# A change to a kernel

A Trainium2 kernel in Tile. Each change is traced through the code before it is run; then its result is given, and at the end why.

## The inputs

From the reference program:

~~~python
D_MODEL = 1024
BATCH = 1
SEQ = 128
DEPTH = 2
DEC_BATCH = 1
DEC_SEQ = 512
PAST_LEN = 128
GRID_W = 64
N_EVEN = (DEPTH + 1) // 2
N_ODD = DEPTH // 2
D_FF = 2816
N_MOD = 9
A_HEADS = 4
A_DK = 128
A_DV = 128
A_W = A_HEADS * A_DK
B_HEADS = 4
B_DK = 64
B_DV = 128
B_QK = B_HEADS * B_DK
B_V = B_HEADS * B_DV
GATE_RANK = 16
GLA_TAU = 16.0
CHUNK = 64
AB_SPLIT = (A_W, A_W, A_W, A_W, A_W, B_QK, B_QK, B_V, B_V, GATE_RANK, GATE_RANK)
AB_IN = sum(AB_SPLIT)
AB_OUT = A_W + B_V
C_HEADS = 16
C_KV_HEADS = 4
C_GROUPS = C_HEADS // C_KV_HEADS
C_HEAD_DIM = 64
C_Q = C_HEADS * C_HEAD_DIM
C_KV = C_KV_HEADS * C_HEAD_DIM
C_SPLIT = (C_Q, C_KV, C_KV)
C_IN = C_Q + 2 * C_KV
WINDOW = 128
BLOCK = 128
ROPE_AXIS_DIM = C_HEAD_DIM // 2
ROPE_FREQS = ROPE_AXIS_DIM // 2
ROPE_BASE = 10000.0
ALPHA = (2.0 * DEPTH) ** 0.25
BETA = (8.0 * DEPTH) ** -0.25
LN_EPS = 1e-5
RMS_EPS = 1e-6
NEG_BIG = -1e30
kernel_name = "hybrid_hgrn2_gla_swa_prefix_dit_step"
~~~

The reference program's inputs, by name, type and shape:

~~~text
x_prompt: float32 [1, 128, 1024]
x_sample: float32 [1, 512, 1024]
state_hgrn: float32 [1, 1, 2, 4, 128, 128]
state_gla: float32 [1, 1, 2, 4, 64, 128]
cache_k: float32 [1, 1, 128, 4, 64]
cache_v: float32 [1, 1, 128, 4, 64]
c: float32 [1, 1024]
c_ctx: float32 [1024]
w_mod: float32 [2, 1024, 9216]
b_mod: float32 [2, 9216]
ln_g: float32 [2, 3, 1024]
ln_b: float32 [2, 3, 1024]
ffn_w1: float32 [2, 2, 1024, 2816]
ffn_w3: float32 [2, 2, 1024, 2816]
ffn_w2: float32 [2, 2, 2816, 1024]
w_in_ab: float32 [1, 1024, 4128]
hgrn_lb: float32 [2, 2, 512]
gla_gate_up: float32 [1, 2, 16, 256]
gla_gate_b: float32 [1, 2, 256]
norm_a: float32 [1, 128]
norm_b: float32 [1, 128]
w_out_ab: float32 [1, 1024, 1024]
w_qkv_c: float32 [1, 1024, 1536]
sink_c: float32 [1, 16]
w_out_c: float32 [1, 1024, 1024]
~~~

## The kernel

This version passes the check below. Parts that the changes do not touch are left out, as marked.

~~~python
import math
from contextlib import ExitStack, nullcontext
import numpy as np
import concourse.bass as bass
import concourse.tile as tile
from concourse import mybir
from concourse._compat import with_exitstack
F32 = mybir.dt.float32
F32R = mybir.dt.float32r
BF16 = mybir.dt.bfloat16
U8 = mybir.dt.uint8
AF = mybir.ActivationFunctionType
ALU = mybir.AluOpType
AX = mybir.AxisListType
P = 128
D = 1024
KT = D // P
NTT = 5
NTOK = NTT * P
FF = 2816
FT = FF // P
ALPHA = 4.0 ** 0.25
LN_EPS = 1e-5
RMS_EPS = 1e-6
DOWN = {1: (0, 1), 3: (2,), 4: (3, 4), 6: (5, 6), 8: (7, 8), 10: (9, 10)}
DOWN_DIRECT = {4: (0, 1, 2, 3), 9: (4, 5, 6, 7, 8), 10: (9, 10)}
PLAIN = 2
HALF = NTOK // 2
NCH = NTOK // 64
@with_exitstack
def tile_backbone(ctx, tc, A):
    nc = tc.nc
    PS = bass.MemoryType.PSUM
    const = ctx.enter_context(tc.tile_pool(name="const", bufs=1))
    xp = ctx.enter_context(tc.tile_pool(name="xp", bufs=1))
    hp = ctx.enter_context(tc.tile_pool(name="hp", bufs=1))
    gp = ctx.enter_context(tc.tile_pool(name="gp", bufs=1))
    lnp = ctx.enter_context(tc.tile_pool(name="lnp", bufs=2))
    rawp = ctx.enter_context(tc.tile_pool(name="rawp", bufs=2))
    wp = ctx.enter_context(tc.tile_pool(name="wp", bufs=4))
    sm = ctx.enter_context(tc.tile_pool(name="sm", bufs=4))
    pst = ctx.enter_context(tc.tile_pool(name="pst", bufs=2, space=PS))
    def cload(name, shape, src, dt=F32):
        t = const.tile(shape, dt, name=name)
        nc.gpsimd.dma_start(t, src)
        return t
    self32 = lnp.tile([4, 2, P], F32, tag="hf", name="self32")
    nc.sync.dma_start(self32, A["sel"])
    ident = cload("ident", [P, P], A["ident"])
    x = [xp.tile([P, D], F32, name=f"x{t}") for t in range(NTT)]
    sel = const.tile([4, 2, P], F32R, name="sel")
    nc.scalar.copy(sel, self32)
    mhalf = const.tile([P, 8], F32, name="mhalf")
# ... lines 54 to 56 left out
    modc = [const.tile([P, 2, 72], F32, name=f"modc{l}") for l in range(2)]
    state = {}
    def after_pow(on=True):
        return tc.issue_after(state["pow"]) if on and "pow" in state else nullcontext()
    def pow_mhalf(dst, src, n):
        state["pow"] = nc.gpsimd.tensor_tensor(dst, src, mhalf[:, 0:n], op=ALU.pow).ins
    def split(raw, dst):
        nc.scalar.copy(dst[:, 0], raw)
        nc.vector.tensor_tensor(dst[:, 1], raw, dst[:, 0].bitcast(F32), op=ALU.subtract)
    def wunit(src, pool=None):
        raw = rawp.tile([P, D], F32, tag="raw", name="raw")
        nc.sync.dma_start(raw, src)
        w = (pool or wp).tile([P, 2, D], F32R, tag="w", name="w")
        split(raw, w)
        return w
    def mm3(out, lhi, llo, rhi, rlo, start, stop, **kw):
        nc.tensor.matmul(out, lhi, rhi, start=start, stop=False, **kw)
        nc.tensor.matmul(out, lhi, rlo, start=False, stop=False, **kw)
        nc.tensor.matmul(out, llo, rhi, start=False, stop=stop, **kw)
    hcur = {}
    def new_h():
        hcur["h"] = hp.tile([P, 2, KT, NTOK], F32R, tag="h", name="h")
    def mod_dot(l, ch, raw, cb, mp, vs=(0, 1)):
        for v in vs:
            j = mp.tile([P, D], BF16, tag="junk", name="junk")
            nc.vector.scalar_tensor_tensor(j, raw, 1.0, cb[v], op0=ALU.mult, op1=ALU.mult,
                                           accum_out=modc[l][:, v, ch:ch + 1])
    def mod_chunk(l, ch, cb, mp):
        raw = lnp.tile([P, D], F32, tag="hf", name="mraw")
        with after_pow():
            nc.sync.dma_start(raw, A["wmod"][l, ch])
        mod_dot(l, ch, raw, cb, mp)
    def mod_part_done(l, part):
        sl = slice(part * 8, part * 8 + 8)
        for v in range(2):
            nc.vector.tensor_tensor(modc[l][:, v, sl], modc[l][:, v, sl], bmod[:, l, sl], op=ALU.add)
    def gate_tile(l, part, half, pool=None):
        g = gp.tile([P, 2, D], F32, tag="gate", name="gate")
        gs = sm.tile([P, 8, 2, 2], F32R, tag="gs", name="gs", bufs=1)
# ... lines 96 to 99 left out
        for q in range(2):
            if pool is None:
                row = lnp.tile([4, 512], F32R, tag="hf", name="grow")
            else:
                row = pool.tile([4, 512], F32R, tag="junk", name="grow")
            pt = pst.tile([4, 512], F32, tag="t", name="gpt")
# ... lines 106 to 109 left out
            for v in range(2):
                ps = pst.tile([P, 512], F32, tag="t", name="gps")
# ... lines 112 to 114 left out
    abc = [const.tile([P, 2, 2, KT], F32, name=f"abc{i}") for i in range(2)]
    def affine_cols(i, l, part_shift, part_scale, ln):
        ab = abc[i]
        for v in range(2):
            s = modc[l][:, v, part_scale * 8:part_scale * 8 + 8]
            sh = modc[l][:, v, part_shift * 8:part_shift * 8 + 8]
            gcol, bcol = lncol[:, 0, ln], lncol[:, 1, ln]
            nc.vector.scalar_tensor_tensor(ab[:, v, 0], s, 1.0, gcol, op0=ALU.add, op1=ALU.mult)
            nc.vector.scalar_tensor_tensor(ab[:, v, 1], s, 1.0, bcol, op0=ALU.add, op1=ALU.mult)
            nc.vector.tensor_tensor(ab[:, v, 1], ab[:, v, 1], sh, op=ALU.add)
        return ab
    def to_hidden(t, src, ab, quarters=(0, 1)):
        v = 1 if t == 4 else 0
        h = hcur["h"]
        sl = slice(t * P, (t + 1) * P)
        hf = lnp.tile([P, KT, P], F32, tag="hf", name="hf")
        for q in quarters:
            ps = pst.tile([P, 4, P], F32, tag="t", name="trps")
# ... lines 133 to 146 left out
    def ln_rows(ln, pool, tag, bufs):
        rows = []
        for i in range(2):
            t = pool.tile([P, D], F32, tag=tag, name="lnbc", bufs=bufs)
            nc.gpsimd.dma_start(t, A["lnrow"][ln, i].unsqueeze(0).to_broadcast([P, D]))
            rows.append(t)
        return rows
    stats = {}
    def half_stats(t, dh):
        if t not in stats:
            stats[t] = sm.tile([P, 2, 6], F32, tag=f"bst{t}", name=f"bst{t}", bufs=1)
        nc.vector.bn_stats(stats[t][:, dh], x[t][:, dh * 512:(dh + 1) * 512])
    def layer_norm(t, ab, rows=None, out=None, hidden=True):
        xt = x[t]
        mv = sm.tile([P, 2], F32, tag="mv", name="mv")
        ve = sm.tile([P, 1], F32, tag="ve", name="ve")
# ... lines 163 to 165 left out
        else:
            nm = sm.tile([P, 1], F32, tag="nmr", name="nmr")
            j = rows[2].tile([P, D], BF16, tag="junk", name="junk")
# ... lines 169 to 171 left out
            j = rows[2].tile([P, D], BF16, tag="junk", name="junk")
            nc.scalar.activation(j, xt, AF.Square, bias=nm, accum_out=mv[:, 1:2])
            nc.vector.tensor_scalar(ve, mv[:, 1:2], 1.0 / D, LN_EPS, op0=ALU.mult, op1=ALU.add)
        rs = sm.tile([P, 1], F32, tag="rs", name="rs")
        pow_mhalf(rs, ve, 1)
        if out is None:
            nm = sm.tile([P, 1], F32, tag="nmr", name="nmr")
# ... lines 179 to 197 left out
    def ln_affine(ln):
        rows = {}
        def one(i, t):
            if i not in rows:
                rows[i] = lnp.tile([P, D], F32, tag="hf", name="lnbc")
                nc.sync.dma_start(rows[i], A["lnrow"][ln, i].unsqueeze(0).to_broadcast([P, D]))
            for h in range(2):
                sl = slice(h * 512, h * 512 + 512)
                nc.vector.tensor_tensor(x[t][:, sl], x[t][:, sl], rows[i][:, sl], op=(ALU.mult, ALU.add)[i])
        return [lambda i=i, t=t: one(i, t) for i in range(2) for t in range(NTT)]
    def fold(t, dh, ps, gate, first, last, eng=None):
        sl = slice(dh * 512, dh * 512 + 512)
        v = 1 if t == 4 else 0
        tmp = sm.tile([P, 512], F32, tag="ftmp", name="ftmp", bufs=2)
        state["dve"] = nc.vector.tensor_tensor(tmp, ps, gate[:, v, sl], op=ALU.mult).ins
        if first:
            nc.vector.scalar_tensor_tensor(x[t][:, sl], x[t][:, sl], ALPHA, tmp, op0=ALU.mult, op1=ALU.add)
        else:
            (eng or nc.vector).tensor_tensor(x[t][:, sl], x[t][:, sl], tmp, op=ALU.add)
        if last:
            half_stats(t, dh)
    def start(cp, gq, psu, raws, product):
        early = {(0, 4): 0, (1, 1): 1, (1, 2): 2}
        crow = lnp.tile([4, D], F32, tag="hf", name="crow")
        nc.sync.dma_start(crow, A["crow"])
        cc = sm.tile([P, KT, 2], F32, tag="cc", name="cc", bufs=1)
        nc.scalar.dma_start(cc, A["ccol"])
        flat = [wp.tile([P, 2, D], F32R, tag="w", name="wst").rearrange("p a b -> p (a b)") for _ in range(4)]
        flat += [gq.tile([P, 2 * 2 * NTOK], F32R, tag="g", name="gst")[:, :2 * D] for _ in range(4)]
# ... lines 227 to 241 left out
        for v in range(2):
            t = cp.tile([P, D], F32, tag="cb", name="cb", bufs=2)
            for q in range(2):
                ps = psu.tile([P, 512], F32, tag="u", name="cbps")
# ... lines 246 to 251 left out
        for q in range(2):
            ps = psu.tile([P, 512], F32, tag="u", name="mps")
# ... lines 254 to 259 left out
            row = lnp.tile([2, 512], F32, tag="hf", name="mrow")
            nc.scalar.copy(row, ps[0:2])
            pt = pst.tile([P, 4, 2], F32, tag="t", name="mpt")
# ... lines 263 to 276 left out
    lbr = const.tile([P, 2, 2, 4], F32, name="lbr")
    nc.gpsimd.dma_start(lbr, A["hgrn_lb"])
    lb = const.tile([P, 2, 2, 4], F32, name="lb")
    mx = sm.tile([P, 2, 4], F32, tag="lbm", name="lbm")
# ... lines 281 to 288 left out
    def ffn_direct(li, gate_spec, fillers, nxt, ln):
        with ExitStack() as c2:
            rawp2 = c2.enter_context(tc.tile_pool(name="rawp2", bufs=2))
            gq = c2.enter_context(tc.tile_pool(name="gq", bufs=6))
            et = c2.enter_context(tc.tile_pool(name="et", bufs=2))
            cp = c2.enter_context(tc.tile_pool(name="cp", bufs=1))
            psu = c2.enter_context(tc.tile_pool(name="psu", bufs=6, space=PS))
            cb = []
            for v in range(2 if li > 0 else 0):
                t = cp.tile([P, D], F32, tag="cb", name="cb", bufs=2)
# ... lines 299 to 304 left out
            def rawtile(src):
                count["raw"] += 1
                t = (rawp if count["raw"] % 4 in (1, 2) else rawp2).tile([P, D], F32, tag="raw", name="raw")
                nc.sync.dma_start(t, src)
                return t
            def first_raws(j):
                for i in range(2):
                    first[i, j] = rawtile(A["w13"][li, 0, i, j])
            def wsplit(raw, home=None):
                if home is None:
                    w = wp.tile([P, 2, D], F32R, tag="w", name="w")
                else:
                    w = home.tile([P, 2, 2, NTOK], F32R, tag="g", name="gw").rearrange("p a b c -> p (a b c)")
                    w = w[:, :2 * D].rearrange("p (a b) -> p a b", a=2)
                split(raw, w)
                return w
            NP = FT // 2
# ... lines 322 to 325 left out
            def step(n):
                at["n"] += n
                with tc.issue_after(state["dve"]):
                    while todo and (ntodo - len(todo)) * (3 * NP - 4 - late) < ntodo * at["n"]:
                        todo.pop(0)(cb, cp)
            def up(p, gt):
                ws, banks = {}, {}
                h = hcur["h"]
                def unit(i, j):
                    if (i, j) not in ws:
                        ws[i, j] = wsplit(first[i, j] if (p, li) == (0, 0) else rawtile(A["w13"][li, p, i, j]))
                    return ws[i, j]
                def part(g, i, j):
                    w = unit(i, j)
                    for m in range(2):
                        if j == 0:
                            banks[g, i, m] = psu.tile([P, 512], F32, tag="u", name="aps")
                        for k in range(4):
                            o = m * 512 + k * P
                            r = h[:, :, 4 * j + k, g * HALF:(g + 1) * HALF]
                            mm3(banks[g, i, m][:, :HALF], w[:, 0, o:o + P], w[:, 1, o:o + P], r[:, 0], r[:, 1],
                                j + k == 0, j == 1 and k == 3)
# ... lines 348 to 366 left out
                for n, (g, i) in enumerate(order):
                    for j in range(1 if n < early else 0, 2):
                        part(g, i, j)
                    v = et.tile([P, HALF], F32, tag="s", name="s")
# ... lines 371 to 378 left out
            def mms(bank, w, g, t, start, stop):
                for i in range(2):
                    o = i * 512
                    mm3(bank, g[:, 0, i, t * P:(t + 1) * P], g[:, 1, i, t * P:(t + 1) * P],
                        w[:, 0, o:o + 512], w[:, 1, o:o + 512], start and i == 0, stop and i == 1)
            def down(pairs, gs):
                n = len(pairs)
                for dh in range(2):
                    banks = [psu.tile([P, 512], F32, tag="u", name="bps") for _ in range(NTT)]
# ... lines 388 to 396 left out
            def down_last(pairs, gs):
# ... lines 398 to 404 left out
                for t in range(NTT):
                    for dh in range(2):
                        bank = psu.tile([P, 512], F32, tag="u", name="bps")
# ... lines 408 to 414 left out
            def product(n):
                if n == 0:
                    gts[0] = gq.tile([P, 2, 2, NTOK], F32R, tag="g", name="g")
                    ups[0] = up(0, gts[0])
                next(ups[0])
            if li == 0:
                cb = start(cp, gq, psu, first_raws, product)
            for p in range(NP):
                if p not in gts:
                    gts[p] = gq.tile([P, 2, 2, NTOK], F32R, tag="g", name="g")
# ... lines 425 to 435 left out
    def ffn_last(li, gate_spec, ln, outs):
        with ExitStack() as c2:
            rawp2 = c2.enter_context(tc.tile_pool(name="rawp2", bufs=2))
            tq = c2.enter_context(tc.tile_pool(name="tq", bufs=1))
            gq = c2.enter_context(tc.tile_pool(name="gq", bufs=2))
            et = c2.enter_context(tc.tile_pool(name="et", bufs=1))
            cp = c2.enter_context(tc.tile_pool(name="cp", bufs=1))
            psu = c2.enter_context(tc.tile_pool(name="psu", bufs=6, space=PS))
            count = {"raw": 0}
            def rawtile(src):
                count["raw"] += 1
                t = (rawp if count["raw"] % 4 in (1, 2) else rawp2).tile([P, D], F32, tag="raw", name="raw")
                nc.sync.dma_start(t, src)
                return t
            h = hcur["h"]
            tt = tq.tile([P, 6 * 4 * HALF], F32R, tag="t", name="tt").rearrange("p (j a k n) -> p j a k n", j=3, a=2, k=4)
            R = {"B11": h[:, :, 0:4, 0:HALF], "B21": h[:, :, 4:8, 0:HALF], "B22": h[:, :, 4:8, HALF:],
                 "T1": h[:, :, 0:4, HALF:], "T2": tt[:, 0], "T3": tt[:, 1], "T4": tt[:, 2]}
            def wsplit(raw):
                w = wp.tile([P, 2, D], F32R, tag="w", name="w")
                split(raw, w)
                return w
            def temp(tag="m"):
                return et.tile([P, HALF], F32, tag=tag, name=tag, bufs=4 if tag == "m" else 2)
# ... lines 460 to 463 left out
                    def terms(eng, a, *rest):
                        dst = temp()
                        for op, b in rest:
                            ins = eng.tensor_tensor(dst, a, b, op=op).ins
                            a = dst
                        return dst, ins
                    def fin(name, raw, eng):
                        hi = R[name][:, 0, k]
                        nc.scalar.copy(hi, raw)
                        eng.tensor_tensor(R[name][:, 1, k], raw, hi.bitcast(F32), op=sub)
# ... lines 474 to 482 left out
            def gsplit(gt, v, fi, j):
                sl = slice(j * HALF, (j + 1) * HALF)
                hi = gt[:, 0, fi, sl]
                nc.scalar.copy(hi, v)
                state["dve"] = nc.vector.tensor_tensor(gt[:, 1, fi, sl], v, hi.bitcast(F32), op=ALU.subtract).ins
            def plain(p, gt, extra):
# ... lines 489 to 493 left out
                def part(g, i, j):
                    w = ws[i, j]
                    for m in range(2):
                        if j == 0:
                            banks[g, i, m] = psu.tile([P, 512], F32, tag="u", name="aps")
                        for k in range(4):
                            o = m * 512 + k * P
                            r = h[:, :, 4 * j + k, g * HALF:(g + 1) * HALF]
                            mm3(banks[g, i, m][:, :HALF], w[:, 0, o:o + P], w[:, 1, o:o + P], r[:, 0], r[:, 1],
                                j + k == 0, j == 1 and k == 3)
# ... lines 504 to 514 left out
            def pair(p, gt, lead):
# ... lines 516 to 518 left out
                X, Y, Z = {}, {}, {}
                def comb(dst, a, b, op):
                    (nc.vector if lead else nc.gpsimd).tensor_tensor(dst, a, b, op=op)
                def prods(banks, w, name, start):
                    for m in range(2):
                        if start:
                            banks[m] = psu.tile([P, 512], F32, tag="u", name="aps")
                        r = R[name]
                        for k in range(4):
                            o = m * 512 + k * P
                            mm3(banks[m][:, :HALF], w[:, 0, o:o + P], w[:, 1, o:o + P], r[:, 0, k], r[:, 1, k],
                                start and k == 0, k == 3, skip_group_check=True)
                def add(dst, a, b, op=ALU.add):
                    nc.vector.tensor_tensor(dst, a, b, op=op)
                def hidden(a, b, i, j):
                    add(a, a, b, ALU.mult)
                    gsplit(gt, a, i, j)
                def m1_done():
                    for m in range(2):
                        nc.scalar.copy(m1[m], X[m][:, :HALF])
                def m5_done():
                    for m in range(2):
                        add(wv[m], m1[m], Z[m][:, :HALF])
                def c11():
                    v = temp("s")
                    nc.scalar.activation(v, X[0][:, :HALF], AF.Silu)
                    hidden(v, X[1][:, :HALF], 0, 0)
                def m6_done():
                    for m in range(2):
                        add(u2[m], Y[m][:, :HALF], m1[m])
                def summed(v, banks, i, j):
                    for m in range(2):
                        add(v[m], v[m], banks[m][:, :HALF])
                        if m == 0:
                            nc.scalar.activation(v[0], v[0], AF.Silu)
                    hidden(v[0], v[1], i, j)
# ... lines 555 to 591 left out
            NP = FT // 2
            def down(pairs, gs):
# ... lines 594 to 600 left out
                def part(t, dh, s):
                    if s == 0:
                        banks[t, dh] = psu.tile([P, 512], F32, tag="u", name="bps")
                    w, g = us[dh][s], gs[s]
                    for i in range(2):
                        o = i * 512
                        mm3(banks[t, dh], g[:, 0, i, t * P:(t + 1) * P], g[:, 1, i, t * P:(t + 1) * P],
                            w[:, 0, o:o + 512], w[:, 1, o:o + 512], s + i == 0, s == n - 1 and i == 1)
# ... lines 609 to 624 left out
            for p in range(NP):
                gts[p] = gt = gq.tile([P, 2, 2, NTOK], F32R, tag="g", name="g")
# ... lines 627 to 638 left out
    def mods(l, parts):
        fl = []
        for p in parts:
            for ch in range(8):
                def f(cb, cp, l=l, p=p, ch=ch):
                    mod_chunk(l, p * 8 + ch, cb, cp)
                    if ch == 7:
                        mod_part_done(l, p)
                fl.append(f)
        return fl
    def out_proj(src, blocks, gate, first, psp, tag, last=False, ab=None, home=None, ready=()):
        us = {kt: wunit(src[kt]) for kt in ready}
        order = [(t, dh) for t in range(NTT) for dh in range(2)]
        nopen = 2 if ready else 0
        banks = {}
        def part(t, dh, kts, ots, start, stop):
            if start:
                banks[t, dh] = psp.tile([P, 512], F32, tag=tag, name="ops")
            sl = slice(t * P, (t + 1) * P)
            for i, kt in enumerate(kts):
                hi, lo = ots[kt]
                mm3(banks[t, dh], hi[:, sl], lo[:, sl], us[kt][:, 0, dh * 512:dh * 512 + 512],
                    us[kt][:, 1, dh * 512:dh * 512 + 512], start and i == 0, stop and i == len(kts) - 1)
# ... lines 662 to 668 left out
        for kt in ots:
# ... lines 670 to 676 left out
    def proj_fm(w, psp, tag, evac, groups=(0, 1)):
        h = hcur["h"]
        for g in groups:
            sl = slice(g * HALF, (g + 1) * HALF)
            ps = psp.tile([P, 512], F32, tag=tag, name="pps")
            for k in range(KT):
                mm3(ps[:, :HALF], w[:, 0, k * P:(k + 1) * P], w[:, 1, k * P:(k + 1) * P],
                    h[:, 0, k, sl], h[:, 1, k, sl], k == 0, k == KT - 1)
            evac(ps[:, :HALF], g * HALF, HALF)
    def proj_tm(ws, psp, tag, evac, tiles=range(NTT)):
        h = hcur["h"]
        for t in tiles:
            ps = psp.tile([P, 512], F32, tag=tag, name="pps")
            for k in range(KT):
                w = ws[k // 4]
                o = (k % 4) * 256
                mm3(ps[:, :256], h[:, 0, k, t * P:(t + 1) * P], h[:, 1, k, t * P:(t + 1) * P],
                    w[:, 0, o:o + 256], w[:, 1, o:o + 256], k == 0, k == KT - 1)
            evac(ps[:, :256], t)
    def mixer_ab(nxt, ln):
        with ExitStack() as c2:
            c1 = c2.enter_context(tc.tile_pool(name="mc1", bufs=1))
            tp = c2.enter_context(tc.tile_pool(name="mtp", bufs=1))
            vsp = c2.enter_context(tc.tile_pool(name="vsp", bufs=1))
            c3 = c2.enter_context(ExitStack())
            ep = c3.enter_context(tc.tile_pool(name="mep", bufs=1))
            psp = c2.enter_context(tc.tile_pool(name="psp", bufs=2, space=PS))
            psc = c2.enter_context(tc.tile_pool(name="psc", bufs=2, space=PS))
            pso = c2.enter_context(tc.tile_pool(name="pso", bufs=2, space=PS))
            masks, ats = [], []
            rsm = c1.tile([P, NTOK + 64], BF16, name="rsm")
            nrm = c1.tile([P, 2], F32, name="nrm")
            gub = c1.tile([P, 2, 2], F32, name="gub")
            def setup():
                with after_pow():
                    setup_tiles()
            def setup_tiles():
                nc.gpsimd.memset(rsm, 1.0)
                nc.gpsimd.memset(rsm.rearrange("p (c t) -> p c t", t=64)[:, :, 0:1], 0.0)
                for d in range(2):
                    m = c1.tile([P, 512], U8, name=f"mk{d}")
                    mf = lnp.tile([P, 512], F32, tag="hf", name="mf")
# ... lines 719 to 721 left out
                for d in range(2):
                    a = c1.tile([P, 512], F32, name=f"ats{d}")
# ... lines 724 to 727 left out
            def scan_unit(q, k, la, d, scale):
                if d == 0:
                    nc.vector.tensor_tensor_scan(la, rsm[:, 0:NTOK], la, 0.0, op0=ALU.mult, op1=ALU.add)
                    last = 63
                else:
                    nc.vector.tensor_tensor_scan(la[:, ::-1], rsm[:, 1:NTOK + 1][:, ::-1], la[:, ::-1], 0.0,
                                                 op0=ALU.mult, op1=ALU.add)
                    last = 0
                bv = la.rearrange("p (c t) -> p c t", t=64)
                qd = tp.tile([P, NTOK], F32, tag="qd", name="qd", bufs=4)
                nc.scalar.activation(qd, la, AF.Exp, scale=scale)
                nc.vector.tensor_tensor(qd, qd, q, op=ALU.mult)
                ki = ep.tile([P, NTOK], F32, tag="ki", name="ki", bufs=2)
                nc.scalar.activation(ki, la, AF.Exp, scale=-scale)
                nc.vector.tensor_tensor(ki, ki, k, op=ALU.mult)
                eb = tp.tile([P, NCH], F32, tag="eb", name="eb", bufs=4)
                nc.scalar.activation(eb, bv[:, :, last], AF.Exp, scale=scale)
                ku = ep.tile([P, NTOK], F32, tag="ku", name="ku", bufs=1)
                nc.vector.tensor_tensor(ku.rearrange("p (c t) -> p c t", t=64),
                                        bv[:, :, last:last + 1].to_broadcast([P, NCH, 64]), bv, op=ALU.subtract)
                nc.scalar.activation(ku, ku, AF.Exp, scale=scale)
                nc.vector.tensor_tensor(ku, ku, k, op=ALU.mult)
                kt = ep.tile([P, NTT, P], F32, tag="kt", name="kt", bufs=3)
                for q4, n in ((0, 4), (4, 1)):
                    ps = pst.tile([P, 4, P], F32, tag="t", name="kps")
                    for i in range(n):
                        t = q4 + i
                        nc.tensor.transpose(ps[:, i], ku[:, t * P:(t + 1) * P], ident)
                    nc.scalar.copy(kt[:, q4:q4 + n], ps[:, :n])
                return qd, ki, kt, eb
            def intra(units, r0, rn, v, h, t0, n):
                for d in range(2):
                    qd, ki = units[d][0], units[d][1]
                    ps = psc.tile([P, 4, P], F32, tag="c", name="atps")
                    for i in range(n):
                        sl = slice((t0 + i) * P, (t0 + i + 1) * P)
                        nc.tensor.matmul(ps[:, i], ki[r0:r0 + rn, sl], qd[r0:r0 + rn, sl], start=i == 0,
                                         stop=i == n - 1, skip_group_check=True)
                    nc.vector.copy_predicated(ats[d][:, :n * P], masks[d][:, :n * P],
                                              ps[:, :n].rearrange("p a b -> p (a b)"))
                att = tp.tile([P, 4, P], F32, tag="att", name="att", bufs=2)
                nc.vector.tensor_tensor(att[:, :n].rearrange("p a b -> p (a b)"),
                                        ats[0][:, :n * P], ats[1][:, :n * P], op=ALU.add)
                o = pso.tile([P, 4, P], F32, tag="o", name="o")
                for i in range(n):
                    nc.tensor.matmul(o[:, i], att[:, i], v[:, t0 + i, h * P:(h + 1) * P], start=i == 0, stop=False,
                                     skip_group_check=True)
                return o
            def chain(order, d, S, heads, unit, done):
                _, _, kt, eb = unit
                upd_chunks = order if done is not None else order[:-1]
                upd, states = {}, {}
                for par in range(2):
                    cs = [c for c in upd_chunks if c % 2 == par]
                    ps = psc.tile([P, 4, P], F32, tag="c", name="ups")
                    rows = slice(par * 64, par * 64 + 64)
                    for i, c in enumerate(cs):
                        for (r0, rn, h, v) in heads:
                            nc.tensor.matmul(ps[r0:r0 + rn, i], kt[rows, c // 2, r0:r0 + rn],
                                             v[rows, c // 2, h * P:(h + 1) * P],
                                             start=i == 0, stop=i == len(cs) - 1, skip_group_check=True)
                        upd[c] = ps[:, i]
                for c in order:
                    states[c] = S
                    if c in upd:
                        Sn = tp.tile([P, P], F32, tag="S", name="Sn", bufs=11)
                        if S is None:
                            nc.vector.tensor_copy(Sn, upd[c])
                        else:
                            nc.vector.scalar_tensor_tensor(Sn, S, eb[:, c:c + 1], upd[c], op0=ALU.mult, op1=ALU.add)
                        S = Sn
                if done is not None:
                    done(d, S)
                return states
            def inter(order, states, heads, unit, outs, t0):
                for c in order[::-1]:
                    if states[c] is None:
                        continue
                    for (r0, rn, h, v), o in zip(heads, outs):
                        p0 = (c % 2) * 64
                        nc.tensor.matmul(o[p0:p0 + 64, c // 2 - t0], unit[0][r0:r0 + rn, c * 64:c * 64 + 64],
                                         states[c][r0:r0 + rn], start=False, stop=False, skip_group_check=True)
            def finish(o, t0, n, h, sg, w, hi, lo):
                sq = tp.tile([P, 4, P], F32, tag="att", name="sq", bufs=2)
                nc.scalar.activation(sq[:, :n], o[:, :n], AF.Square)
                ss = sm.tile([P, 4], F32, tag="ss", name="ss")
                nc.vector.tensor_reduce(ss[:, :n], sq[:, :n], op=ALU.add, axis=AX.X)
                nc.vector.tensor_scalar(ss[:, :n], ss[:, :n], 1.0 / P, RMS_EPS, op0=ALU.mult, op1=ALU.add)
                rs = sm.tile([P, 4], F32, tag="rs4", name="rs4")
                pow_mhalf(rs[:, :n], ss[:, :n], n)
                on = tp.tile([P, 4, P], F32, tag="att", name="on", bufs=2)
                nc.vector.tensor_tensor(on[:, :n], o[:, :n], rs[:, :n].unsqueeze(2).to_broadcast([P, n, P]),
                                        op=ALU.mult)
                nc.vector.tensor_tensor(on[:, :n], on[:, :n], sg[:, t0:t0 + n, h * P:(h + 1) * P], op=ALU.mult)
                tps = pst.tile([P, 4, P], F32, tag="t", name="otps")
                for i in range(n):
                    nc.tensor.transpose(tps[:, i], on[:, i], ident)
                sl = slice(t0 * P, (t0 + n) * P)
                src = tps[:, :n].rearrange("p a b -> p (a b)")
                nc.scalar.activation(hi[:, sl], src, AF.Copy, scale=w)
                nc.vector.scalar_tensor_tensor(lo[:, sl], src, w, hi[:, sl].bitcast(F32), op0=ALU.mult,
                                               op1=ALU.subtract)
# ... lines 830 to 833 left out
            ots = {}
            un = {}
            opened = {}
            st0 = {}
            keep = {}
            def silu(dst, ps):
                nc.scalar.activation(dst, ps, AF.Abs)
                nc.scalar.activation(dst, dst, AF.Exp, scale=-1.0)
                nc.scalar.activation(dst, dst, AF.Ln, bias=1.0)
                nc.vector.scalar_tensor_tensor(dst, ps, 0.0, dst, op0=ALU.min, op1=ALU.subtract)
                nc.scalar.activation(dst, dst, AF.Exp)
                return nc.vector.tensor_tensor(dst, dst, ps, op=ALU.mult).ins
            def V(pi):
                v = vsl[pi] = vsp.tile([P, NTT, 256], F32, tag="vv", name="v", bufs=3)
                ws = [wunit(A["win_tm"][pi * 4 + i]) for i in range(2)]
                def value_evac(ps, t):
                    if pi >= 2:
                        nc.scalar.copy(v[:, t], ps)
                        return
                    with tc.issue_after(silu(v[:, t], ps)):
                        if pi == 1:
                            aff[5 + t]()
                proj_tm(ws, psp, "p", value_evac)
            def SG(pi):
                sg = sgl[pi] = vsp.tile([P, NTT, 256], F32, tag="vv", name="sg", bufs=3)
                ws = [wunit(A["win_tm"][pi * 4 + 2 + i]) for i in range(2)]
                def gate_evac(ps, t):
                    with tc.issue_after(silu(sg[:, t], ps)):
                        if pi == 0:
                            aff[t]()
                proj_tm(ws, psp, "p", gate_evac)
            def PA(h):
                s0 = tp.tile([P, 2, P], F32, tag="s0", name="s0", bufs=2)
# ... lines 867 to 869 left out
                for d in range(2):
                    w = wunit(A["win_fm"][h * 3 + d])
                    f = tp.tile([P, NTOK], F32, tag="f", name="f", bufs=2)
                    mn = ep.tile([P, NTOK], F32, tag="ku" if d == 0 else "q", name="mn", bufs=1)
                    def ev(ps, o, n, f=f, mn=mn):
                        nc.scalar.activation(f[:, o:o + n], ps, AF.Abs)
                        nc.vector.tensor_scalar(mn[:, o:o + n], ps, 0.0, None, op0=ALU.min)
# ... lines 877 to 887 left out
                for d in range(2):
# ... lines 889 to 895 left out
                    k = tp.tile([P, NTOK], F32, tag="k", name="k", bufs=2)
# ... lines 897 to 900 left out
                q = ep.tile([P, NTOK], F32, tag="q", name="q", bufs=1)
# ... lines 902 to 905 left out
            def PB(pj):
                s0 = tp.tile([P, 2, P], F32, tag="s0", name="s0", bufs=2)
# ... lines 908 to 911 left out
                gup = ep.tile([P, 2, P], F32, tag="gup", name="gup", bufs=1)
                nc.gpsimd.dma_start(gup, A["gate_up"][:, :, pj * P:(pj + 1) * P].rearrange("s p n -> p s n"))
                if pj == 0:
                    w = wunit(A["win_fm"][16])
                    keep["bz"] = lnp.tile([P, NTOK], F32, tag="hf", name="bz")
                    proj_fm(w, psp, "p", lambda ps, o, n: nc.scalar.copy(keep["bz"][:, o:o + n], ps))
                las, mns = [], []
                for d in range(2):
                    la = tp.tile([P, NTOK], F32, tag="f", name="la", bufs=2)
                    mn = ep.tile([P, NTOK], F32, tag="ku" if d == 0 else "q", name="mn", bufs=1)
                    for g in range(2):
                        sl = slice(g * HALF, (g + 1) * HALF)
                        ps = psp.tile([P, 512], F32, tag="p", name="lps")
                        nc.tensor.matmul(ps[:, :HALF], gup[:, d], keep["bz"][:, sl], start=True, stop=True)
                        nc.scalar.activation(la[:, sl], ps[:, :HALF], AF.Abs, bias=gub[:, d, pj:pj + 1])
                        nc.vector.tensor_scalar(mn[:, sl], ps[:, :HALF], gub[:, d, pj:pj + 1], 0.0,
# ... lines 928 to 937 left out
                k = tp.tile([P, NTOK], F32, tag="k", name="k", bufs=2)
                proj_fm(w, psp, "p", lambda ps, o, n: nc.scalar.copy(k[:, o:o + n], ps))
                w = wunit(A["win_fm"][12 + pj * 2])
                q = ep.tile([P, NTOK], F32, tag="q", name="q", bufs=1)
                proj_fm(w, psp, "p", lambda ps, o, n: nc.scalar.activation(q[:, o:o + n], ps, AF.Copy, scale=0.125))
                un[4 + pj] = [scan_unit(q, k, las[d], d, 1.0 / 16.0) for d in range(2)]
            def heads_of(u):
                if u < 4:
                    return [(0, P, u % 2, vsl[u // 2])]
                return [(0, 64, 0, vsl[u - 2]), (64, 64, 1, vsl[u - 2])]
            def saver(u):
                def save(d, S):
                    if u < 4:
                        nc.gpsimd.dma_start(A["new_hgrn"][d, u], S)
                    else:
                        o = 2 * (u - 4)
                        nc.gpsimd.dma_start(A["new_gla"][d, o:o + 2].rearrange("h p e -> (h p) e"), S)
                return save
            def C(u, sample):
                t0, n, order = (0, 4, samp) if sample else (4, 1, prom)
                heads = heads_of(u)
                outs = [intra(un[u], r0, rn, v, h, t0, n) for (r0, rn, h, v) in heads]
                states = [chain(order[d], d, st0[u][:, d] if sample else None, heads, un[u][d],
                                None if sample else saver(u)) for d in range(2)]
                for d in range(2):
                    inter(order[d], states[d], heads, un[u][d], outs, t0)
                opened[u, sample] = outs
            def F(u, sample):
                pi = u // 2 if u < 4 else u - 2
                t0, n = (0, 4) if sample else (4, 1)
                if pi not in ots:
                    ots[pi] = {}
                    tags = ("f", "k", "f", "k") if pi == 3 else ("ot",) * 4
                    for h in range(2):
                        ots[pi][2 * pi + h] = [tp.tile([P, NTOK], F32R, tag=tags[2 * h + i], name="ot",
                                                       bufs=2 if pi == 3 else 4) for i in range(2)]
                for (r0, rn, h, v), o in zip(heads_of(u), opened.pop((u, sample))):
                    finish(o, t0, n, h, sgl[pi], nrm[:, pi // 2:pi // 2 + 1], *ots[pi][2 * pi + h])
            def DD(pi):
                for _ in out_proj(A["wout_ab"], lambda: ots[pi], keep["gate"], pi == 0, psp, "p"):
                    pass
            def CF(u, sample):
                C(u, sample)
                F(u, sample)
            PA(0)
            keep["gate"] = gate_tile(0, 5, False)
            V(0)
            SG(0)
            C(0, True)
            F(0, True)
            CF(0, False)
            PA(1)
            C(1, True)
            V(1)
            F(1, True)
            CF(1, False)
            PA(2)
            DD(0)
            C(2, True)
            SG(1)
            F(2, True)
            CF(2, False)
            PA(3)
            C(3, True)
# ... lines 1002 to 1020 left out
            keep["home"] = c3.enter_context(tc.tile_pool(name="wlast", bufs=2))
            for _ in last:
                pass
    def mixer_c(nxt, ln):
        with ExitStack() as c2:
            c1 = c2.enter_context(tc.tile_pool(name="cc1", bufs=1))
            tp = c2.enter_context(tc.tile_pool(name="ctp", bufs=1))
            psu = c2.enter_context(tc.tile_pool(name="psu", bufs=6, space=PS))
            tab = c1.tile([P, 2, 4, 64], F32, name="tab")
            nc.gpsimd.dma_start(tab, A["rope"])
            mkl = tp.tile([P, 2, P], F32, tag="qst", name="mkl", bufs=1)
            nc.gpsimd.dma_start(mkl, A["mask_c"])
            mk = c1.tile([P, 2, P], BF16, name="mk")
            nc.vector.tensor_copy(mk, mkl)
            idb = c1.tile([P, P], BF16, name="idb")
            nc.vector.tensor_copy(idb, ident)
            idr = c1.tile([P, P], F32R, name="idr")
            nc.vector.tensor_copy(idr, ident)
            snk = c1.tile([P, 2, 16], F32, name="snk")
            nc.gpsimd.dma_start(snk[:, 0], A["sink"].unsqueeze(0).to_broadcast([P, 16]))
            nc.vector.tensor_scalar(snk[:, 1], snk[:, 0], -1.0, None, op0=ALU.mult)
            kS = c1.tile([P, 4, 2, 6, P], F32R, name="kS")
            vt = c1.tile([P, 6, 256], F32, name="vt")
            POS = {0: 0, 1: 1, 2: 2, "c": 3, 3: 4, "p": 5}
            def rope(dst, ps, t):
                cos = tab[:, 0, t:t + 1].to_broadcast([P, 4, 64])
                nc.vector.tensor_tensor(dst, ps, cos, op=ALU.mult)
                tmp = tp.tile([P, 4, 64], F32, tag="rt", name="rt", bufs=2)
                s5 = ps.rearrange("p h (a z f) -> p h a z f", a=2, z=2)
                d5 = tmp.rearrange("p h (a z f) -> p h a z f", a=2, z=2)
                sn = tab[:, 1, t].rearrange("p (a z f) -> p a z f", a=2, z=2)
                for z in range(2):
                    nc.vector.tensor_tensor(d5[:, :, :, z], s5[:, :, :, 1 - z],
                                            sn[:, :, z].unsqueeze(1).to_broadcast([P, 4, 2, 16]), op=ALU.mult)
                nc.vector.tensor_tensor(dst, dst, tmp, op=ALU.add)
            def keys(kr, pos):
                ks = tp.tile([P, 4, 2, P], F32R, tag="pr", name="kst", bufs=2)
                nc.scalar.copy(ks[:, :, 0, 0:64], kr)
                nc.scalar.copy(ks[:, :, 1, 64:128], kr)
                nc.vector.tensor_tensor(ks[:, :, 0, 64:128], kr, ks[:, :, 0, 0:64].bitcast(F32), op=ALU.subtract)
                nc.scalar.copy(ks[:, :, 1, 0:64], ks[:, :, 0, 64:128].bitcast(F32))
                for q in range(2):
                    ps = pst.tile([P, 4, P], F32R, tag="t", name="ktp")
                    for i in range(4):
                        nc.tensor.transpose(ps[:, i], ks[:, q * 2 + i // 2, i % 2], idr)
                    nc.scalar.copy(kS[:, q * 2:q * 2 + 2, :, pos],
                                   ps.rearrange("p (a b) e -> p a b e", a=2))
            kc = tp.tile([P, 4, 64], F32, tag="kr", name="kc", bufs=2)
# ... lines 1069 to 1072 left out
            def k_evac(ps, t):
                kr = tp.tile([P, 4, 64], F32, tag="kr", name="kr", bufs=2)
                pv = ps.rearrange("p (h e) -> p h e", h=4)
                aff[t]()
                if t < 4:
                    rope(kr, pv, t)
                    keys(kr, POS[t])
                else:
                    nc.scalar.copy(kr, pv)
                    nc.gpsimd.dma_start(A["new_k"], kr)
                    keys(kr, POS["p"])
            def v_evac(ps, t):
                nc.scalar.copy(vt[:, t], ps)
                aff[5 + t]()
                if t == 4:
                    nc.gpsimd.dma_start(A["new_v"].rearrange("p h e -> p (h e)"), vt[:, 4])
# ... lines 1089 to 1095 left out
            def stage_a(u):
# ... lines 1097 to 1100 left out
                ps = psu.tile([P, 512], F32, tag="u", name="qps")
# ... lines 1102 to 1107 left out
                qr = tp.tile([P, 4, 64], F32, tag="qr", name="qr", bufs=1)
# ... lines 1109 to 1112 left out
                qs = tp.tile([P, 4, P], F32R, tag="qst", name="qst", bufs=1)
# ... lines 1114 to 1116 left out
            def stage_a2(u):
                qs = qsts.pop(u)
                tps = pst.tile([P, 4, P], F32R, tag="t", name="qtp")
                for i in range(4):
                    nc.tensor.transpose(tps[:, i], qs[:, i], idr)
                qSs[u] = tp.tile([P, 4, P], F32R, tag="qS", name="qS", bufs=3)
                nc.scalar.copy(qSs[u], tps)
            def stage_b(u, e):
                j, t = divmod(u, NTT)
                blks = blocks[t]
                W = len(blks) * P
# ... lines 1128 to 1134 left out
                pr = tp.tile([P, 2, 512], F32, tag="pr", name="pr", bufs=2)
                prs[u, e] = pr
                mx = sm.tile([P, 2], F32, tag="mx", name="mx")
                banks = []
                for i in range(2):
                    ps = psu.tile([P, 512], F32, tag="u", name="sps")
# ... lines 1141 to 1156 left out
                nm = sm.tile([P, 2], F32, tag="nm", name="nm")
                nc.vector.scalar_tensor_tensor(nm, mx, -0.125, nsk, op0=ALU.mult, op1=ALU.min)
                es = sm.tile([P, 2], F32, tag="es", name="es")
                nc.vector.tensor_tensor(es, psk, nm, op=ALU.add)
                nc.scalar.activation(es, es, AF.Exp)
                rsum = sm.tile([P, 2], F32, tag="rsum", name="rsum")
# ... lines 1163 to 1169 left out
            def stage_c(u, e):
                nb = len(blocks[u % NTT])
                pr = prs.pop((u, e))
                pT = tp.tile([P, 4, 2, P], F32, tag="pT", name="pT", bufs=3)
                for i in range(2):
                    tps = psu.tile([P, 4, P], F32, tag="u", name="ptp")
                    for c in range(nb):
                        nc.tensor.transpose(tps[:, c], pr[:, i, c * P:(c + 1) * P], ident)
                    nc.scalar.copy(pT[:, :nb, i], tps[:, :nb])
                pTu[u, e] = pT
            def stage_c2(u):
# ... lines 1181 to 1184 left out
                po = psu.tile([P, 512], F32, tag="u", name="po")
# ... lines 1186 to 1191 left out
                ot = tp.tile([P, 2, 2, P], F32R, tag="ot", name="ot", bufs=2)
# ... lines 1193 to 1195 left out
            def stage_d(u):
# ... lines 1197 to 1203 left out
                for dh in range(2):
                    ps = psu.tile([P, 512], F32, tag="u", name="ops")
# ... lines 1206 to 1211 left out
            NU = 4 * NTT
# ... lines 1213 to 1233 left out
    outs = [A["y_sample"][t * P:(t + 1) * P, :] for t in range(4)] + [A["y_prompt"]]
# ... lines 1235 to 1240 left out
_OUTS = [("y_prompt", (128, 1024)), ("y_sample", (512, 1024)), ("new_hgrn", (2, 4, 128, 128)),
         ("new_gla", (2, 4, 64, 128)), ("new_k", (128, 4, 64)), ("new_v", (128, 4, 64))]
def _layout(i):
# ... lines 1244 to 1262 left out
    def fm(c0, n=P):
        u = np.zeros((D, P), np.float32)
        u[:, :n] = w[:, c0:c0 + n]
        return u.reshape(KT, P, P).transpose(1, 0, 2).reshape(P, D)
    def tm(m, c0):
        u = m[:, c0:c0 + 256].reshape(2, 4, P, 256).transpose(0, 2, 1, 3).reshape(2, P, D)
        return [u[0], u[1]]
# ... lines 1270 to 1305 left out
    a["mask_fb"] = f(np.stack([np.tile(same & (m <= l), (1, 4)), np.tile(same & (m >= l), (1, 4))]))
# ... lines 1307 to 1317 left out
def kernel(**inputs):
# ... lines 1319 to 1322 left out
    A = {}
    for name, arr in _layout({k: np.asarray(v) for k, v in inputs.items()}).items():
        arrays[f"in_{name}"] = arr
        A[name] = nc.dram_tensor(f"in_{name}", arr.shape, mybir.dt.from_np(arr.dtype), kind="ExternalInput").ap()
    for name, shape in _OUTS:
        A[name] = nc.dram_tensor(f"out_{name}", shape, F32, kind="ExternalOutput").ap()
# ... lines 1329 to 1336 left out
~~~

## The check

Each version is built for the chip and then run in the instruction-level simulator with its race detector on. The run must end, and the outputs must be finite and agree with the reference within bounds. A version can fail by a data race, a semaphore race, a deadlock, NaN or inf, wrong values, a read of memory that it has not written, or a refusal by the build. The simulator fills memory that was never written with NaN and refuses most reads of bytes that still belong to an earlier tile. Tile gives a tile its slot at its first write; tiles of one tag take their slots in the order in which the code first writes them, while other ready work may be reordered; a deadlock over slots is found when the kernel is built.

## Change 1, to the kernel above

~~~diff
--- before.py
+++ after.py
@@ -756,37 +756,48 @@
                     nc.scalar.copy(kt[:, q4:q4 + n], ps[:, :n])
                 return qd, ki, kt, eb
             def intra(units, r0, rn, v, h, t0, n):
-                for d in range(2):
+                banks = [psc.tile([P, 4, P], F32, tag="c", name="atps") for _ in range(2)]
+                ins = None
+                for d in (1, 0):
                     qd, ki = units[d][0], units[d][1]
-                    ps = psc.tile([P, 4, P], F32, tag="c", name="atps")
-                    for i in range(n):
-                        sl = slice((t0 + i) * P, (t0 + i + 1) * P)
-                        nc.tensor.matmul(ps[:, i], ki[r0:r0 + rn, sl], qd[r0:r0 + rn, sl], start=i == 0,
-                                         stop=i == n - 1, skip_group_check=True)
+                    with tc.issue_after(ins) if ins else nullcontext():
+                        for i in range(n):
+                            sl = slice((t0 + i) * P, (t0 + i + 1) * P)
+                            last = nc.tensor.matmul(banks[d][:, i], ki[r0:r0 + rn, sl], qd[r0:r0 + rn, sl],
+                                                    start=i == 0, stop=i == n - 1, skip_group_check=True).ins
+                    ins = last
+                for d in (1, 0):
                     nc.vector.copy_predicated(ats[d][:, :n * P], masks[d][:, :n * P],
-                                              ps[:, :n].rearrange("p a b -> p (a b)"))
+                                              banks[d][:, :n].rearrange("p a b -> p (a b)"))
                 att = tp.tile([P, 4, P], F32, tag="att", name="att", bufs=2)
                 nc.vector.tensor_tensor(att[:, :n].rearrange("p a b -> p (a b)"),
                                         ats[0][:, :n * P], ats[1][:, :n * P], op=ALU.add)
                 o = pso.tile([P, 4, P], F32, tag="o", name="o")
-                for i in range(n):
-                    nc.tensor.matmul(o[:, i], att[:, i], v[:, t0 + i, h * P:(h + 1) * P], start=i == 0, stop=False,
-                                     skip_group_check=True)
-                return o
+                def put():
+                    for i in range(n):
+                        nc.tensor.matmul(o[:, i], att[:, i], v[:, t0 + i, h * P:(h + 1) * P], start=i == 0,
+                                         stop=False, skip_group_check=True)
+                return o, put
             def chain(order, d, S, heads, unit, done):
                 _, _, kt, eb = unit
                 upd_chunks = order if done is not None else order[:-1]
                 upd, states = {}, {}
-                for par in range(2):
+                banks = [psc.tile([P, 4, P], F32, tag="c", name="ups") for _ in range(2)]
+                ins = None
+                for par in (1, 0):
                     cs = [c for c in upd_chunks if c % 2 == par]
-                    ps = psc.tile([P, 4, P], F32, tag="c", name="ups")
+                    ps = banks[par]
                     rows = slice(par * 64, par * 64 + 64)
-                    for i, c in enumerate(cs):
-                        for (r0, rn, h, v) in heads:
-                            nc.tensor.matmul(ps[r0:r0 + rn, i], kt[rows, c // 2, r0:r0 + rn],
-                                             v[rows, c // 2, h * P:(h + 1) * P],
-                                             start=i == 0, stop=i == len(cs) - 1, skip_group_check=True)
-                        upd[c] = ps[:, i]
+                    with tc.issue_after(ins) if ins else nullcontext():
+                        for i, c in enumerate(cs):
+                            for (r0, rn, h, v) in heads:
+                                last = nc.tensor.matmul(ps[r0:r0 + rn, i], kt[rows, c // 2, r0:r0 + rn],
+                                                        v[rows, c // 2, h * P:(h + 1) * P],
+                                                        start=i == 0, stop=i == len(cs) - 1,
+                                                        skip_group_check=True).ins
+                            upd[c] = ps[:, i]
+                    ins = last if cs else ins
+                state["ups"] = ins
                 for c in order:
                     states[c] = S
                     if c in upd:
@@ -805,8 +816,10 @@
                         continue
                     for (r0, rn, h, v), o in zip(heads, outs):
                         p0 = (c % 2) * 64
-                        nc.tensor.matmul(o[p0:p0 + 64, c // 2 - t0], unit[0][r0:r0 + rn, c * 64:c * 64 + 64],
-                                         states[c][r0:r0 + rn], start=False, stop=False, skip_group_check=True)
+                        ins = nc.tensor.matmul(o[p0:p0 + 64, c // 2 - t0], unit[0][r0:r0 + rn, c * 64:c * 64 + 64],
+                                               states[c][r0:r0 + rn], start=False, stop=False,
+                                               skip_group_check=True).ins
+                return ins
             def finish(o, t0, n, h, sg, w, hi, lo):
                 sq = tp.tile([P, 4, P], F32, tag="att", name="sq", bufs=2)
                 nc.scalar.activation(sq[:, :n], o[:, :n], AF.Square)
@@ -959,8 +972,13 @@
                 outs = [intra(un[u], r0, rn, v, h, t0, n) for (r0, rn, h, v) in heads]
                 states = [chain(order[d], d, st0[u][:, d] if sample else None, heads, un[u][d],
                                 None if sample else saver(u)) for d in range(2)]
-                for d in range(2):
-                    inter(order[d], states[d], heads, un[u][d], outs, t0)
+                with tc.issue_after(state["ups"]):
+                    for _, put in outs:
+                        put()
+                outs = [o for o, _ in outs]
+                ins = inter(order[1], states[1], heads, un[u][1], outs, t0)
+                with tc.issue_after(ins):
+                    inter(order[0], states[0], heads, un[u][0], outs, t0)
                 opened[u, sample] = outs
             def F(u, sample):
                 pi = u // 2 if u < 4 else u - 2
~~~

### Trace

**Step 1. Hunks in order.**
- `intra`: both `atps` tiles (pool `psc`, tag `c`, 2 slots) are declared first. The matmuls run d=1 then d=0, chained by `issue_after`, followed by both `copy_predicated`. The `o` matmuls move into a closure `put`.
- `chain`: both `ups` tiles are declared first and filled par=1 then par=0. `state["ups"]` keeps the last matmul.
- `inter`: returns its last matmul.
- `C`: the puts run behind `state["ups"]`, then inter of d=1, then inter of d=0 behind d=1's last matmul. This touches `pso` tag `o` (2 slots), `tp` tag `att` (2) and tag `S` (11).

**Step 2. Slots of tag `c` in intra.**
Can two live `atps` tiles wait on each other? First writes are `banks[1]`, then `banks[0]`, taking two slots. Each tile has one reader, `copy_predicated(ats[d]...)`, in the order 1, 0. Neither reader needs anything beyond its own bank, `ats` and the masks. For u≥4, the second head's d=1 tile needs the first head's d=1 copy to be done, and that copy depends only on matmuls already issued. The order of the copies matches the order of the writes, so the slots turn over.

**Step 3. Values in intra.**
`banks[d][:, i]` with i = 0..3 fills 4×128 fp32 = 2 KiB, one bank. `start=i == 0` clears that bank's bits only, and later columns overwrite. Each direction has its own bank, so neither `start` disturbs the other. The masks and `ats` keep index d. The sum into `att` reads both `ats` tiles after both copies. The values are unchanged.

**Step 4. `att` and the deferred `put`.**
For u=4 there are two heads, so two `att` tiles stay live until both puts. Tag `att` has `bufs=2`, and `sq` and `on` come only in `finish`, which the code writes after the puts. Does anything between the first write and `put` ask for a third? `chain` takes only `ups` and `Sn`, so two slots suffice. The closure holds its own call's `o`, `att`, `v`, `h`, `t0` and `n`, since each call of `intra` has its own frame.

**Step 5. `ups` in chain.**
Sample, d=0: the printed shapes (`t0, n = 0, 4`) give 512 tokens, 8 chunks of 64. `samp` itself is left out, but inter must reach both 64-row halves of four tiles. `upd_chunks = order[:-1]` has 7 entries: 3 of one parity and 4 of the other, at most 4 columns in a bank. For the prompt there are 2 chunks, one per parity. `last` is bound whenever `cs` is non-empty, and `ins = last if cs else ins` covers the other case.
Chain d=1 needs the two `c` slots back from chain d=0. Their readers are the d=0 `Sn` operations on VectorE, `Sn1`..`Sn7`, which need only `ups`, `eb` and `st0`. These seven fit in the 11 slots of tag `S` once the preceding unit's states are read. The `ups` matmuls of d=1 therefore go ahead.

**Step 6. `put` behind `state["ups"]`.**
`state["ups"]` is the last update matmul of d=1. It waits for no put: its operands are `kt` and `v`, and its bank is freed by the d=0 `Sn` operations. This edge closes no cycle. The `o` slots are freed by the `finish` of older units, written earlier.

**Step 7. Slots of tag `S`.**
`Sn = tp.tile([P, P], F32, tag="S", name="Sn", bufs=11)`. How many are wanted before any is released? Take C(0, True):
- chain d=0 writes Sn1..Sn7. `states[c] = S` comes before the update, so the first chunk keeps `st0` and the other seven chunks keep Sn1..Sn7.
- chain d=1 writes Sn8..Sn14, likewise.

All fourteen are read by inter, through `states[c][r0:r0 + rn]`. Before the change, inter of d=0 came first. Sn8..Sn11 took the last four slots, Sn12 waited, and inter d=0 read Sn7..Sn1 without needing any d=1 state. Slots came free and Sn12..Sn14 followed.

Now `ins = inter(order[1], ...)` comes first, and inter d=0 sits in `with tc.issue_after(ins)`. By hand:
- Slots: Sn1..Sn7 in seven, Sn8..Sn11 in four, none free.
- Sn12 needs a release. Sn1..Sn7 are released only after inter d=0 reads them, and inter d=0 is behind `ins`.
- `for c in order[::-1]` makes inter d=1 begin with the last chunk, whose state is Sn14. Its following trips take Sn13, Sn12, Sn11, ..., Sn8, and at the end `st0`, which is the matmul returned as `ins`.
- The first trip needs Sn14, which needs Sn13 and Sn12 through the recurrence. Sn12 has no slot.

The wait loop is Sn12 → release of a d=0 state → inter d=0 → `ins` → the earlier d=1 inter matmuls → Sn14 → Sn12.

**Step 8. Can reordering escape the loop?**
The link from `ins` back to the Sn14 matmul rests on order inside one `o` bank. If the matmul on `st0` or Sn8 could be hoisted ahead of the Sn14 one, `ins` would be ready early, or Sn8 would be freed. All eight write the same `o` tile, which is one bank, at disjoint places `o[p0:p0 + 64, c // 2 - t0]`.
Tile gives two TensorE instructions in one bank their queue order. The kernel needs that too: `start=i == 0` on `o[:, 0]` must precede the `start=False` matmuls on the other columns, because `first_mm` clears the bits of the whole bank. The Trainium skill's page "PSUM — Partial Sum Buffer" says that the clear covers the full 2 KiB bank in the quadrants written. A free swap across disjoint columns would break sums, so the d=1 matmuls stay in code order. Slots of one tag are also claimed in code order, so Sn12 cannot be skipped. The loop holds unless the scheduler swaps disjoint writes in one bank.

**Step 9. Prompt units.**
For `n = 1`, each direction writes 2 `Sn`, four in total, within 11 slots. The first chunk's state is None and is skipped, but the second gives inter a matmul, so `ins` is bound on return. No fault lies here.

**Step 10. Collisions and values elsewhere.**
Inter matmuls on 64-row halves for u≥4 keep their old regions. d=1 before d=0 only alters the order of fp32 adds, which is negligible. All new PSUM operands are fp32 matmul outputs. The row halves of `ups` still have one bank per parity, and their order is fixed by `issue_after`.

**Step 11. Weighing.**
The intra, put and ups changes close. The swap of the inter order leaves fourteen states asking for eleven slots, with every release behind a state that has no slot. It is met at the first sample unit, C(0, True), while slots are being assigned. Forecast: the build finds a deadlock. The remaining doubt is whether the scheduler may hoist matmuls on disjoint parts of a bank.

Verdict before the run: it deadlocks (chance of passing: 9 in 100).

### Result

The version deadlocked.

~~~text
DeadlockException: Deadlock detected!
Tile s0_5799 (needed by I-5800, InstDMACopy from kernel.py::880) is waiting for a slot of tag 's0' (without tag= or offset=, a tile's tag is its name) of pool 'mtp' (bufs=2); all of that tag's slots are held by s0_4453, s0_5235.
Tile gup_7764 (needed by I-7765, InstDMACopy from kernel.py::926) is waiting for a slot of tag 'gup' (without tag= or offset=, a tile's tag is its name) of pool 'mep' (bufs=1); all of that tag's slots are held by gup_6995.
Tile atps_5192 (needed by I-5193, InstMatmult from kernel.py::766) is waiting for a slot of tag 'c' of pool 'psc' (bufs=2); all of that tag's slots are held by ups_5127, ups_5128.
Tile Sn_5144 (needed by I-5145, InstTensorScalarPtr from kernel.py::808) is waiting for a slot of tag 'S' of pool 'mtp' (bufs=11); all of that tag's slots are held by Sn_5113, Sn_5115, Sn_5117, Sn_5119, Sn_5121, Sn_5123, Sn_5125, Sn_5136, Sn_5138, Sn_5140, Sn_5142.
Tile ki_5437 (needed by I-5438, InstActivation from kernel.py::741) is waiting for a slot of tag 'ki' (without tag= or offset=, a tile's tag is its name) of pool 'mep' (bufs=2); all of that tag's slots are held by ki_4671, ki_4694.
Tile ku_5465 (needed by I-5466, InstTensorTensor from kernel.py::746) is waiting for a slot of tag 'ku' (without tag= or offset=, a tile's tag is its name) of pool 'mep' (bufs=1); all of that tag's slots are held by ku_5442.
Tile f_5806 (needed by I-5833, InstActivation from kernel.py::888) is waiting for a slot of tag 'f' (without tag= or offset=, a tile's tag is its name) of pool 'mtp' (bufs=2); all of that tag's slots are held by f_5242, f_5303.
Tile pps_5869 (needed by I-5870, InstMatmult from kernel.py::73) is waiting for a slot of tag 'p' of pool 'psp' (bufs=2); all of that tag's slots are held by pps_5808, pps_5835.
[cut]
~~~

## Trying a fix

Step 7 found this fault: the eleven holders of tag `S` are seven d=0 states, Sn_5113 to Sn_5125, and four d=1 states, Sn_5136 to Sn_5142; Sn_5144 is its Sn12. The direction that `inter` reads first must be chained first, without more slots. The message is cut.

~~~diff
--- before.py
+++ after.py
@@ -971,6 +971,6 @@
                 heads = heads_of(u)
                 outs = [intra(un[u], r0, rn, v, h, t0, n) for (r0, rn, h, v) in heads]
-                states = [chain(order[d], d, st0[u][:, d] if sample else None, heads, un[u][d],
-                                None if sample else saver(u)) for d in range(2)]
+                states = {d: chain(order[d], d, st0[u][:, d] if sample else None, heads, un[u][d],
+                                   None if sample else saver(u)) for d in (1, 0)}
                 with tc.issue_after(state["ups"]):
                     for _, put in outs:
~~~

The seven d=1 states now take slots first, with four of d=0 behind them. The d=1 `inter` needs none of the missing three, so its reads free seven slots. `state["ups"]` becomes the last d=0 update, whose banks the d=1 `Sn` operations free. No tile grows and every operand keeps its direction. The remaining risk is a second slot wait on `att` or `o` in left-out calls of `C` and `F`; passing is likely. Chance of passing: 85 in 100.

The patched version passed the check.

The run confirms that chaining d=1 first removes the wait; the patched version was not run on a chip. The patch cures the fault and keeps the change's `inter` order. It gives up the old `chain` order, so `state["ups"]` is now the last d=0 update.

## Why change 1 failed

The rule that decides the case comes from the code and the message: an added order edge must not put a slot's release behind the tile that waits for that slot. Before the change `inter` read the directions in the order in which `chain` wrote them, so the states that held the oldest slots were read without needing any state still waiting for one.

On a chip. The build stops while the instructions are being ordered, so no program exists and nothing reaches a chip.

The trace in hindsight. The forecast before the first run was right, and step 7 decided it. One sentence of step 8 goes too far: the bank-wide clear of `start=i == 0` means that no inter matmul may pass the put, but among the `start=False` inter matmuls of one direction a swap across disjoint places would not break sums, so this is no reason for them to stay in code order.

Step 8 rested partly on a guess about builder behaviour, that matmuls on disjoint parts of one `o` bank are not hoisted. The result shows that no such reordering rescued this build. The contents of `samp` and `prom` are left out, so the chunk counts in steps 5 and 9 were inferred from `t0, n`; the seven holders support the sample count.

The patched version keeps the puts behind `state["ups"]`, but that name now stands for the last d=0 update. Its pass shows that the edge closes no cycle in that form.

To carry over. When a change reverses two consumers or adds `issue_after` between them, count the tiles that their producers write against `bufs`. If the total exceeds the slots, check that the consumer releasing the oldest tiles does not wait on one that needs a tile still without a slot.
